# A change to a kernel

A Trainium2 kernel in raw Bass. Each change is traced through the code before it is run; then its result is given, and at the end why.

## The inputs

From the reference program:

~~~python
D_MODEL = 2048
BATCH = 1
SEQ = 256
DEPTH = 2
CHUNK = 64
N_MIXERS = 2
N_FOX = (DEPTH + 1) // 2
N_RWKV = DEPTH // 2
FOX_HEADS = 16
FOX_HEAD_DIM = D_MODEL // FOX_HEADS
Q_BLOCK = 128
RWKV_HEAD_DIM = 64
RWKV_HEADS = D_MODEL // RWKV_HEAD_DIM
DECAY_LORA = 96
AAA_LORA = 96
GATE_LORA = 256
D_FF = 5632
CONV_WIDTH = 3
NORM_EPS = 1e-6
GN_EPS = 64e-5
kernel_name = "hybrid_fox_rwkv7_convffn_adaln"
_drawn_inputs = setup_inputs
def setup_inputs(seed: int = 0) -> dict:
    key = jax.random.key(seed)
    ks = jax.random.split(key, 32)
    D, F, H, N = D_MODEL, D_FF, FOX_HEADS, RWKV_HEAD_DIM
    nrm = lambda k, shape, s: jax.random.normal(k, shape, jnp.float32) * s
    return {
        "x": nrm(ks[0], (BATCH, SEQ, D), 1.0),
        "c": nrm(ks[1], (BATCH, D), 1.0),
        "mod_w": nrm(ks[2], (DEPTH, D, 6 * D), 0.5 * D ** -0.5),
        "mod_b": nrm(ks[3], (DEPTH, 6 * D), 0.01),
        "norm_g": 1.0 + nrm(ks[4], (DEPTH, 4, D), 0.05),
        "fox_w_in": nrm(ks[5], (N_FOX, D, 3 * D + H), D ** -0.5),
        "fox_b_f": jax.random.uniform(ks[6], (N_FOX, H), jnp.float32, 1.0, 5.0),
        "fox_w_out": nrm(ks[7], (N_FOX, D, D), D ** -0.5),
        "rwkv_mu": jax.random.uniform(ks[8], (N_RWKV, 6, D), jnp.float32),
        "rwkv_w0": jax.random.uniform(ks[9], (N_RWKV, D), jnp.float32, -6.0, -1.0),
        "rwkv_w1": nrm(ks[10], (N_RWKV, D, DECAY_LORA), D ** -0.5),
        "rwkv_w2": nrm(ks[11], (N_RWKV, DECAY_LORA, D), 0.1 * DECAY_LORA ** -0.5),
        "rwkv_a0": nrm(ks[12], (N_RWKV, D), 0.1),
        "rwkv_a1": nrm(ks[13], (N_RWKV, D, AAA_LORA), D ** -0.5),
        "rwkv_a2": nrm(ks[14], (N_RWKV, AAA_LORA, D), 0.1 * AAA_LORA ** -0.5),
        "rwkv_g1": nrm(ks[15], (N_RWKV, D, GATE_LORA), D ** -0.5),
        "rwkv_g2": nrm(ks[16], (N_RWKV, GATE_LORA, D), GATE_LORA ** -0.5),
        "rwkv_k_k": 0.85 + nrm(ks[17], (N_RWKV, D), 0.05),
        "rwkv_k_a": 1.0 + nrm(ks[18], (N_RWKV, D), 0.05),
        "rwkv_r_k": nrm(ks[19], (N_RWKV, RWKV_HEADS, N), 0.1),
        "rwkv_w_r": nrm(ks[20], (N_RWKV, D, D), D ** -0.5),
        "rwkv_w_k": nrm(ks[21], (N_RWKV, D, D), D ** -0.5),
        "rwkv_w_v": nrm(ks[22], (N_RWKV, D, D), D ** -0.5),
        "rwkv_w_o": nrm(ks[23], (N_RWKV, D, D), D ** -0.5),
        "rwkv_gn_w": 1.0 + nrm(ks[24], (N_RWKV, D), 0.05),
        "rwkv_gn_b": nrm(ks[25], (N_RWKV, D), 0.01),
        "ffn_w_in": nrm(ks[26], (DEPTH, D, 2 * F), D ** -0.5),
        "ffn_conv_w": nrm(ks[27], (DEPTH, CONV_WIDTH, 2 * F), CONV_WIDTH ** -0.5),
        "ffn_conv_b": nrm(ks[28], (DEPTH, 2 * F), 0.01),
        "ffn_w_out": nrm(ks[29], (DEPTH, F, D), F ** -0.5),
    }
def setup_inputs(seed=0):
    import zlib
    import numpy as np
    out = dict(_drawn_inputs(seed))
    spreads = {}
    factors = {'rwkv_w1': 8.0,
     'rwkv_w2': 8.0,
     'rwkv_a0': 4.289,
     'rwkv_a1': 4.235,
     'rwkv_a2': 4.248,
     'rwkv_gn_w': 4.083,
     'rwkv_gn_b': 8.0,
     'ffn_conv_b': 8.0}
    for name, (base, spread) in spreads.items():
        noise = np.random.default_rng([zlib.crc32(name.encode()), seed]).standard_normal(out[name].shape)
        drawn = base * np.exp(spread * noise) if base else spread * noise
        out[name] = __import__('jax').numpy.asarray(drawn.astype(out[name].dtype))
    for name, factor in factors.items():
        out[name] = (out[name] * factor).astype(out[name].dtype)
    return out
~~~

## The kernel

This version passes the check below. Parts that the changes do not touch are left out, as marked.

~~~python
import math
from contextlib import ExitStack
import numpy as np
import concourse.bass as bass
from concourse import mybir
F32 = mybir.dt.float32
F32R = mybir.dt.float32r
I32 = mybir.dt.int32
ALU = mybir.AluOpType
ACT = mybir.ActivationFunctionType
AX_X = mybir.AxisListType.X
ds = bass.ds
P = 128
D = 2048
S = 256
FF = 5632
KT = D // P
FT = FF // P
TT = S // P
SLAB = 256
NSLAB = D // SLAB
HEADS = 16
GATE_ROWS = 48
# ... lines 24 to 30 stand in the diff
DECAY_RATE = -math.exp(-0.5)
UP_ITERS = FF // SLAB
# ... lines 33 to 39 left out
C_CONVW = 544
C_CONVB = C_CONVW + 6 * 2 * FT
C_ALL = C_CONVB + 2 * 2 * FT
MODT = 96
# ... lines 44 to 50 left out
LEVELS = 6
# ... lines 52 to 69 left out
        lower = (h // m == q // m + 1) & ((q // m) % 2 == 0)
        upper = (q // m == h // m + 1) & ((h // m) % 2 == 0)
# ... lines 72 to 78 left out
    def __init__(self, iters, pattern, early=0, gemv=0):
# ... lines 80 to 82 left out
        self.iters, self.pattern = iters, pattern
# ... lines 84 to 101 left out
    def raw(self, k):
        ring, n = self.place[k]
        return ring * NR + (self.ring0[ring] + n) % NR
# ... lines 105 to 123 left out
    def __init__(self, sem, names, first=""):
        self.sem, self.names, self.first, self.next = sem, names.split(), first.split(), 0
        assert len(set(self.names + self.first)) == len(self.names + self.first), names
    def inc(self, name):
        n = self.next - len(self.first)
        due = self.first[self.next] if n < 0 else self.names[n % len(self.names)]
        assert due == name, (due, name)
        self.next += 1
        return self.sem, 1
    def at(self, name, i=0):
        if name in self.first:
            return self.sem, self.first.index(name) + 1
        return self.sem, i * len(self.names) + (len(self.first) + self.names.index(name) + 1)
# ... lines 137 to 148 left out
def trunk(nc, a, out):
# ... lines 150 to 160 left out
    ph_rkv = [None] + [Phase(4, "W" * 8, early=3) for _ in range(2)]
    ph_chunk = Phase(8, "m" * (KT // 2), gemv=1)
    ph_rwkv_out = Phase(2, "WWWW" + spread(12, KT, "M"), early=4)
    ph_up[1] = Phase(UP_ITERS, "W" * 8, early=4)
    ph_down[1] = Phase(2, "WWWW" + spread(4 * DOWN_PIECES - 4, KT), early=4)
# ... lines 166 to 173 stand in the diff
            return ctx.enter_context(nc.semaphore(name))
        top = nc.sbuf_usable_end
        base = (nc.sbuf_base + 31) // 32 * 32
        O_X = base
        O_XS = O_X + 4 * KT * S
        O_RAW = O_XS + 8 * KT * S
        O_HI = O_RAW + NR * 4096
        O_LO = O_HI + NH * 4096
        O_ACT = O_LO + NH * 4096
        O_SMALL = O_ACT + 8 * FT * S
        def at(name, offset, shape, dt=F32):
            n = 4
            for s in shape[1:]:
                n *= s
            return nc.alloc_sbuf_tensor_at(name, shape, dt, offset=offset), offset + n
        def take(region, name, shape, dt=F32):
            region[0] = (region[0] + 31) // 32 * 32
            t, region[0] = at(name, region[0], shape, dt)
            assert region[0] <= region[1], (name, region)
            return t
        x, _ = at("x", O_X, [P, KT, S])
        xs, _ = at("xs", O_XS, [P, KT, 2, S], F32R)
        y, _ = at("y", O_XS, [P, KT, S])
        sq, _ = at("sq", O_XS + 4 * KT * S, [P, KT, S])
        raw, _ = at("raw", O_RAW, [P, NR, 1024])
        whi, _ = at("whi", O_HI, [P, NH, 4, SLAB], F32R)
        wlo, _ = at("wlo", O_LO, [P, NH, 4, SLAB], F32R)
        act, _ = at("act", O_ACT, [P, FT, 2, S], F32R)
        small = [O_SMALL, top]
        col = take(small, "col", [P, C_ALL])
        con = take(small, "con", [P, K_MAIN])
        mod = take(small, "mod", [P, 2 * MODT])
        cact = take(small, "cact", [P, KT])
        cexp = take(small, "cexp", [P, KT])
        ncol = take(small, "ncol", [P, KT])
# ... lines 209 to 215 stand in the diff
        sqsum, _ = at("sqsum", o_sum_up, [P, 2 * S])
        o_macc = small[0] = (small[0] + 31) // 32 * 32
        o_mfin_up = small[0] = (small[0] + 31) // 32 * 32
        mfin_up = take(small, "mfin_up", [P, 768])
        o_macc = small[0]
        macc = take(small, "macc", [P, 1024])
        mfin = take(small, "mfin", [P, 1024])
        fend = small[0]
        ub, e = at("ub", o_macc, [P, 4, S + 2])
        tb4, _ = at("tb4", o_macc, [P, 4, S])
        vb, e = at("vb", (e + 31) // 32 * 32, [P, 4, S])
        small[0] = max(small[0], e)
# ... lines 228 to 231 left out
        tb8 = take(r, "tb8", [P, 8, S])
# ... lines 233 to 258 left out
        raw2, _ = at("raw2", O_SMALL - NR * 4096, [P, NR, 1024])
        slots = [raw[:, n, :] for n in range(NR)] + [raw2[:, n, :] for n in range(NR)]
        rk, _ = at("rk", O_ACT, [P, KT, 2, S])
        O_V = O_ACT + 8 * KT * S
        O_HB = O_V + 8 * KT * S
        vfm, _ = at("vfm", O_V, [P, KT, S])
# ... lines 265 to 273 left out
        xsb, _ = at("xsb", O_V, [P, KT, 2, S], F32R)
# ... lines 275 to 286 left out
        zsb = take(r1, "zsb", [P, 2, CH, HD])
        lnm = take(r1, "lnm", [P, 2, CH, HD])
# ... lines 289 to 292 left out
        rr, lka, ut, gate, bonv = [], [], [], [], []
# ... lines 294 to 309 left out
        hw0 = take(r, "hw0", [P, 2, KT])
# ... lines 311 to 313 left out
        cst = take(r1, "cst", [P, KT, 32])
        nr8 = take(r1, "nr8", [P, 8])
        sd8 = take(r1, "sd8", [P, 8])
        nrb, _ = at("nrb", o_mfin_up, [P, 8, HD])
        sdb = take(r3, "sdb", [P, 8, HD])
        lw = take(r3, "lw", [P, 4, SLAB])
        rhs_s, _ = at("rhs_s", o_mfin_up + 4 * 8 * HD, [P, 2, HD])
# ... lines 321 to 323 left out
        xout = take(r, "xout", [P, TT, D])
        duo = [ctx.enter_context(nc.psum_tensor(f"ps{b}{b + 1}", [P, 2, 512], F32)) for b in (0, 2)]
# ... lines 326 to 331 stand in the diff
        eps = [con[:, K_EPS:K_EPS + 1], con[:, K_EPS + 1:K_EPS + 2]]
        raw_in = [sem(f"raw_in{n}") for n in range(2 * NR)]
# ... lines 334 to 339 left out
        gemv_out = sem("gemv_out")
# ... lines 341 to 343 left out
        def steps(name, names, first=""):
            return Steps(sem(name), names, first)
        groups = range(4)
# ... lines 347 to 361 stand in the diff
        fg_v = steps("fg_v", "one sel lo z abs min ls neg nhi nlo nparts")
        fx_a = steps("fx_a", "q k v")
        at_pe = steps("at_pe", "s t o")
        at_v = steps("at_v", "sel0 sel1 sm0 sm1 m00 m01 m10 m11 rd d00 d01 d10 d11 p0 p1 lo0 lo1")
        at_a = steps("at_a", "e00 e01 e10 e11 hi0 hi1")
        up = [dict(a1=steps(f"up{n}_a1", "t0 t1 g"), a2=steps(f"up{n}_a2", "t0 t1 hi"),
# ... lines 368 to 376 left out
        hd_pe = steps("hd_pe", "lora lg n2 nx bon")
# ... lines 378 to 383 left out
        pr_v = steps("pr_v", "ub0 arb0 lk0 ub1 arb1 lk1 ln tb "
# ... lines 385 to 394 left out
        mod_w = [feat(a["mod_w"][n]) for n in range(2)]
# ... lines 396 to 425 left out
        def scaled_tile(t):
            return (vb if t // 4 % 2 else tb4)[:, t % 4, :]
# ... lines 428 to 463 left out
        def _(sp):
# ... lines 465 to 540 left out
            def lora_second(i):
                sp.dma_start(lw[0:LORA, 0, :], a["rwkv_w2"][0][:, ds(i * SLAB, SLAB)]).then_inc(lw_in, 16)
                sp.dma_start(lw[0:LORA, 1, :], a["rwkv_a2"][0][:, ds(i * SLAB, SLAB)]).then_inc(lw_in, 16)
                sp.dma_start(lw[:, 2:4, :], a["rwkv_g2"][0].rearrange("(k p) n -> p k n", p=P)[
                    :, :, ds(i * SLAB, SLAB)]).then_inc(lw_in, 16)
            for j in (1, 2):
# ... lines 547 to 549 left out
                if j == 1:
                    sp.wait_ge(*mix_sum.at("sum", 8 * 6 - 1))
                    lora_second(0)
            sp.wait_ge(*norm[2]["a"].at("hi7"))
            sp.dma_start(lvl[:, :, :], a["consts"][:, K_LEVEL:K_LEVEL + LEVELS * P].rearrange(
                "p (l s) -> p l s", l=LEVELS)).then_inc(lvl_in, 16)
            def gemv_pieces(i):
                for k in range(KT // 2):
# ... lines 558 to 578 stand in the diff
            up_pieces(1)
            out_pieces(ph_down[1], w_down[1], DOWN_PIECES, 1, 80)
            for n in range(8):
                sp.wait_ge(*fin_a.at(f"x{n}"))
                cols = slice((n // 2) * 4 * P, (n // 2 + 1) * 4 * P)
                sp.dma_start(out[0].rearrange("(t p) d -> p t d", p=P)[:, n % 2, cols],
                             xout[:, n % 2, cols]).then_inc(out_done, 16)
            sp.wait_ge(out_done, 16 * 8)
        @block.gpsimd
        def _(pool):
            def sum_squares(n):
                o = outp[n]
                for s in range(NSLAB - 1):
                    pool.wait_ge(*o["a"].at("sq", s))
                    src = sq[:, 2 * s:2 * s + 2, :].rearrange("p t s -> p (t s)")
                    if s == 0:
                        pool.tensor_copy(sqsum[:, :], src).then_inc(*o["g"].inc("add"))
# ... lines 596 to 600 left out
            def products(i, q):
                t0, g_ = i * 2, hd_g
# ... lines 603 to 654 left out
        def _(sc):
            def hi(ph, i, w):
                k = ph.w_at[w]
                slot, half = ph.raw(k), ph.half(w)
# ... lines 659 to 661 left out
                sc.activation(whi[:, half, :, :].rearrange("p k n -> p (k n)"), slots[slot],
                              ACT.Copy).then_inc(w_hi, 1)
# ... lines 664 to 670 left out
            def laps(n, body):
                body(0, True)
                with sc.Fori(1, n) as i:
                    body(i, False)
            def x_squares(n, x_ready):
                s = norm[n]
                for g in groups:
                    sc.wait_ge(*x_ready(g))
# ... lines 679 to 685 stand in the diff
                    sc.wait_ge(*s["v"].at(f"t{r_}"))
                    for t in range(2 * r_, 2 * r_ + 2):
                        dst = hb[:, t, 1:S + 1] if n == 2 else xs[:, t, 0, :]
                        last = sc.activation(dst, tb8[:, t % 8, :] if n == 0 else scaled_tile(t), ACT.Identity, bias=shift_col(n, t))
                    last.then_inc(*s["a"].inc(f"hi{r_}"))
            def out_proj(n, ph, per_slab, following=None):
                o = outp[n]
                def low_half(slab):
                    sc.wait_ge(w_used, ph.weight(slab // 4, (slab % 4 + 1) * per_slab - 1))
                    sc.activation(y[:, 2 * slab:2 * slab + 2, :], duo[slab % 2][:, :, S:2 * S],
                                  ACT.Copy).then_inc(*o["a"].inc("b"))
                def squared(slab):
                    sc.wait_ge(*o["u"].at("u", slab))
                    sc.activation(sq[:, 2 * slab:2 * slab + 2, :], y[:, 2 * slab:2 * slab + 2, :],
                                  ACT.Square).then_inc(*o["a"].inc("sq"))
                    if n < 3:
                        if slab == 0:
                            sc.wait_ge(*o["v"].at("gain"))
                        sc.wait_ge(*o["a"].at("sq", slab))
# ... lines 705 to 708 left out
                for slab in range(NSLAB):
                    for q in range(per_slab):
# ... lines 711 to 713 left out
                        done = slab - 1 if behind else slab - 2
                        if q == behind and done >= 0:
                            squared(done)
                if not behind:
                    squared(NSLAB - 2)
                sc.activation(rtab[:, :], eps[0], ACT.Sqrt)
                early(following, 0, 1)
# ... lines 721 to 727 stand in the diff
            sc.activation(cexp[:, :], ps[6][:, 0:KT], ACT.Exp, scale=-1.0).then_inc(*se_a.inc("cexp"))
            sc.dma_start(xtok[:, :, :], a["x"][0].rearrange("(t p) d -> p t d", p=P)).then_inc(x_in, 16)
# ... lines 730 to 941 left out
            def sigmoids(i):
                t0 = i * 2
                sc.wait_ge(*hd_pe.at("lora", i))
                for b, nm in ((1, "sa"), (0, "sw")):
                    for p in range(2):
                        sc.activation(sig[:, b, p, :], ps[4 + b][:, p * S:p * S + S], ACT.Tanh,
                                      bias=hw0[:, b, ds(t0 + p, 1)], scale=0.5).then_inc(*hd_a.inc(f"{nm}{p}"))
            def key_norm(i):
                sc.wait_ge(*hd_pe.at("n2", i))
                sc.activation(nr8[:, :], ps[5][:, 0:8], ACT.Sqrt).then_inc(*hd_a.inc("nrm"))
            def decay_products(i):
                sc.wait_ge(*hd_v.at("cs", i))
                sc.activation(pairs(pcum)[:, :, 1:HD + 1], csum[:, :].rearrange("p (c s) -> p c s", s=HD), ACT.Exp,
                              scale=DECAY_RATE).then_inc(*hd_a.inc("pc"))
                sc.activation(flat(pinv), csum[:, :], ACT.Exp, scale=-DECAY_RATE).then_inc(*hd_a.inc("pinv"))
            def gates(i, q, again):
                sc.wait_ge(*hd_pe.at("lg", i))
                if again:
# ... lines 960 to 966 stand in the diff
                gates(i, q, False)
            def chunk_lap(i, q, prep=True, turn=True, ahead=True):
                n_ = i - 1
                def out(name, bank):
                    if turn:
                        sc.wait_ge(*sc_pe.at(name, n_))
                        sc.activation((rhs_s if name[0] == "r" else sa)[:, :, :].rearrange("p a s -> p (a s)"),
                                      bank[:, 0:2 * HD], ACT.Copy).then_inc(*sc_a.inc(name))
                def tokens_out(name, dst, b):
                    if prep:
                        sc.wait_ge(*pr_pe.at(f"{name}tok", i))
                        sc.activation(dst[q][:, :, :, :].rearrange("p a c s -> p (a c s)"), ps[b][:, :],
                                      ACT.Copy).then_inc(*pr_a.inc(f"{name}t"))
                def z_out(n):
                    if prep:
                        for p in range(2):
                            sc.wait_ge(*pr_pe.at(f"z{n}p{p}", i))
                            sc.activation(zsb[:, p, :, :].rearrange("p c s -> p (c s)"), ps[p][:, 0:S],
                                          ACT.Copy).then_inc(*pr_a.inc(f"z{n}p{p}"))
# ... lines 986 to 993 stand in the diff
                out("sa0", ps[5])
# ... lines 995 to 1002 left out
                if turn:
# ... lines 1004 to 1006 left out
                    sc.activation(flat(yc), ps[6][:, :], ACT.Copy).then_inc(*sc_a.inc("y"))
# ... lines 1008 to 1046 left out
        def _(v):
# ... lines 1048 to 1054 left out
            def adaln(ph, i, m):
# ... lines 1056 to 1068 left out
                v.wait_ge(raw_done, ph.done(i, ph.m_at[m - 1]))
                if kt == KT - 1 and not at_start(i, ph.unit0 + u):
                    v.wait_ge(mod_summed, ph.unit(i, u - 1))
                v.scalar_tensor_tensor(full[:, 0:cols] if kt == KT - 1 else part[:, 0:cols], slots[slot][:, 0:cols],
                                       cact[:, kt:kt + 1], part[:, 0:cols], ALU.mult, ALU.add).then_inc(raw_done, 1)
            def adaln_out(ph, i, u=0):
                n = unit_cols[ph] // P
                v.wait_ge(mod_summed, ph.unit(i, u))
                if ph is ph_first:
                    def both(at_col):
                        return at_col.rearrange("p (b t) -> p b t", b=2)
                    v.tensor_tensor(both(mod[:, 0:2 * KT])[:, :, 4 * u:4 * u + 4], both(pmod[:, 0:n]),
                                    both(col[:, C_MODB:C_MODB + 2 * KT])[:, :, 4 * u:4 * u + 4],
# ... lines 1082 to 1089 stand in the diff
                for c in ph.pattern:
                    if c == "W":
# ... lines 1092 to 1104 left out
                        lo(ph, 0, w)
            def laps(n, body):
# ... lines 1107 to 1117 stand in the diff
                scale = MODT * layer + 3 * KT * which + KT
                v.wait_ge(mod_written, (None, ph_fox_out.unit(1), ph_down[0].unit(1), ph_rwkv_out.unit(1))[n])
                v.scalar_tensor_tensor(gain_in[:, :], mod[:, scale:scale + KT], 1.0,
                                       col[:, C_NORM + 64 * layer + 32 * which:C_NORM + 64 * layer + 32 * which + KT],
                                       ALU.add, ALU.mult).then_inc(*s["v"].inc("gain"))
                v.wait_ge(*s["v"].at("gain"))
                for r_ in range(9):
                    if r_ < 8:
# ... lines 1126 to 1132 stand in the diff
                        v.wait_ge(*s["a"].at(f"hi{r_ - 1}"))
                        for t in range(2 * r_ - 2, 2 * r_):
                            last = v.scalar_tensor_tensor(xs[:, t, 1, :], scaled_tile(t), shift_col(n, t),
# ... lines 1136 to 1142 left out
            def gains(n):
# ... lines 1144 to 1146 left out
                v.wait_ge(mod_written, (ph_fox.unit(6), ph_up[0].unit(0), ph_chunk.unit(7), ph_down[1].unit(1))[n])
                v.tensor_tensor(gain_out[:, :], mod[:, gt:gt + KT], col[:, g0:g0 + KT], ALU.mult).then_inc(
                    *outp[n]["v"].inc("gain"))
            def residual(n, ph, following):
                o = outp[n]
# ... lines 1152 to 1170 stand in the diff
                        v.wait_ge(*o["v"].at(f"t{h}"))
                        v.tensor_tensor(x[:, 4 * h:4 * h + 4, :], x[:, 4 * h:4 * h + 4, :], y[:, 4 * h:4 * h + 4, :],
                                        ALU.add).then_inc(*o["v"].inc(f"x{h}"))
                v.wait_ge(*o["v"].at("x3"))
# ... lines 1175 to 1178 left out
            v.reciprocal(cexp[:, :], cexp[:, :]).then_inc(*se_v.inc("ce"))
# ... lines 1180 to 1196 left out
            def first_scaled(u):
# ... lines 1198 to 1200 left out
                v.scalar_tensor_tensor(gain_in[:, part], mod[:, KT + 4 * u:KT + 4 * u + 4], 1.0,
                                       col[:, C_NORM + 4 * u:C_NORM + 4 * u + 4],
                                       ALU.add, ALU.mult).then_inc(*s["v"].inc(f"gain{u}"))
                v.wait_ge(*s["v"].at(f"gain{u}"))
                for r_ in (2 * u, 2 * u + 1):
# ... lines 1206 to 1212 stand in the diff
                s = norm[0]
                for r_ in (2 * u, 2 * u + 1):
                    v.wait_ge(*s["a"].at(f"hi{r_}"))
                    for t in range(2 * r_, 2 * r_ + 2):
                        last = v.scalar_tensor_tensor(xs[:, t, 1, :], tb8[:, t % 8, :], shift_col(0, t),
                                                      xs[:, t, 0, :].bitcast(F32), ALU.add, ALU.subtract)
                    last.then_inc(*s["v"].inc(f"lo{r_}"))
            def gate_weights():
                v.tensor_copy(oner[:, :], ones[0:GATE_ROWS, :]).then_inc(*fg_v.inc("one"))
# ... lines 1222 to 1473 left out
            v.tensor_copy(cst[:, :, 0], cact[:, :]).then_inc(*pr_v.inc("cst"))
# ... lines 1475 to 1668 left out
        def _(pe):
# ... lines 1670 to 1691 left out
            def paired_tile(ph, q, k, n, w, bank, src):
                kt, half = PIECE_KT * q + k, ph.half(w)
                for m in range(2):
                    pe.matmul(ps[bank + m][:, :], whi[:, half, k, m * P:m * P + P],
                              src[:, kt, :, :].rearrange("p u s -> p (u s)"), start=kt == 0, stop=False,
                              skip_group_check=True)
# ... lines 1698 to 1700 left out
            def paired_slab(ph, i, w0_, bank, src, ready=None, n=4, only=None, between=None):
                for q in range(n) if only is None else only:
                    w = w0_ + q
                    pe.wait_ge(raw_done, ph.done(i, ph.w_at[w]))
                    for k in range(PIECE_KT):
                        if ready and k % 2 == 0 and ready(2 * q + k // 2):
                            pe.wait_ge(*ready(2 * q + k // 2))
# ... lines 1708 to 1711 left out
            def first_rwkv_out(first, count):
                for kt in range(first, first + count):
                    q, k = divmod(kt, PIECE_KT)
                    if k == 0:
                        pe.wait_ge(raw_done, ph_rwkv_out.done(0, ph_rwkv_out.w_at[q]))
                    if kt == KT - 2:
                        pe.wait_ge(*sc_v.ended(8))
                    last = paired_tile(ph_rwkv_out, q, k, 4, q, 0, act)
# ... lines 1720 to 1726 stand in the diff
                    else:
                        pe.wait_ge(raw_done, ph.done(i, ph.m_at[u * KT + KT - 1]))
                    if not at_start(i, ph.unit0 + u):
                        pe.wait_ge(mod_written, ph.unit(i, u - 1))
                full = sums(ph)[1]
                for t in range(n * part // parts, n * (part + 1) // parts):
                    last = pe.matmul(pmod[:, t:t + 1], full[:, t * P:t * P + P], ones[:, 0:1], start=True, stop=True,
# ... lines 1734 to 1746 stand in the diff
                    for s in range(4):
                        if started and i == 0 and s == 0:
                            continue
                        paired_slab(ph, i, s * per_slab, 2 * (s % 2), act, n=per_slab,
                                    ready=(lambda r_: ready if r_ == 2 * per_slab - 2 else None)
                                    if i == 0 and s == 0 else None,
                                    between=(lambda q: adaln_sum(ph, 0, 0, q, 4) if q < 4 else None)
# ... lines 1754 to 1765 stand in the diff
            pe.wait_ge(x_in, 16)
            pe.wait_ge(*se_v.at("cact"))
            for g in range(8):
                if g >= 3:
                    pe.wait_ge(*se_v.at(f"x{g - 3}"))
                for m in range(2):
                    for t in range(TT):
                        last = pe.transpose(ps[4 + g % 3][:, m * S + t * P:m * S + t * P + P],
# ... lines 1774 to 1782 stand in the diff
                pe.wait_ge(*fx_a.at("k", a_))
                pe.wait_ge(*fg_v.at("one"))
                pe.wait_ge(*at_v.at("sel1", a_))
                for h in range(2):
                    for t in range(2):
                        dst = ps[3 + h][:, 0:P] if t == 0 else ps[3 + h][:, P:3 * P]
                        n = P * (t + 1)
                        pe.matmul(dst, qf[:, h, t * P:t * P + P], kf[:, h, 0:n], start=True, stop=False,
                                  skip_group_check=True)
                        last = pe.matmul(dst, oner[:, :], nsel[:, h, 0:n], start=False, stop=True,
                                         skip_group_check=True)
# ... lines 1794 to 1800 left out
            def values(a_):
                pe.wait_ge(*at_v.at("p1", a_))
                pe.wait_ge(*fx_a.at("v", a_))
                for h in range(2):
                    pe.matmul(ps[3 + h][:, 0:S], vt_fox[:, 0, h * P:h * P + P], pt[:, h, 0:S], start=True, stop=False,
                              skip_group_check=True)
# ... lines 1807 to 1809 left out
            def gate_logits(u):
                pe.wait_ge(*fg_v.at("lo"))
                for kt in range(4 * u, 4 * u + 4):
                    for h, (s_, w_) in enumerate(((0, wfh), (1, wfh), (0, wfl))):
                        last = pe.matmul(ps[3][0:GATE_ROWS, 0:S], w_[:, kt, :], xs[:, kt, s_, :],
                                         start=kt == 0 and h == 0, stop=kt == KT - 1 and h == 2)
                if u == 3:
# ... lines 1817 to 1822 stand in the diff
                    slab(ph_first, 0, part, 4, part, xs, tokens=part == 2, only=(u,), step=3)
            def fox_lap(i, first):
                scores(i - 1)
                slab(ph_fox, i - 1, 0, 4, 0, xs,
                     between=None if first else lambda q: adaln_sum(ph_fox, i - 2, 0, q, 3) if q < 3 else None)
# ... lines 1828 to 1876 left out
            def small_mm(dst, lhs, rhs, start=True, stop=True):
                return pe.matmul(dst, lhs, rhs, start=start, stop=stop, skip_group_check=True)
# ... lines 1879 to 1909 left out
            def gemv(i, b):
                if b == 0 and not at_start(i, ph_chunk.unit0):
                    pe.wait_ge(mod_written, ph_chunk.unit(i, -1))
                for k in (2 * b, 2 * b + 1):
                    pe.wait_ge(raw_in[ph_chunk.raw(k)], ph_chunk.landed(i, k))
                waited(pe)
                for k in (2 * b, 2 * b + 1):
# ... lines 1917 to 1925 stand in the diff
                pe.wait_ge(*hd_a.at("sa1", i))
                pe.wait_ge(*hd_g.at("sqk", i))
                compact(ps[5], 0, sqk, hd_pe.inc("n2"))
            def kk_spread(i):
                pe.wait_ge(*hd_v.at("nrc", i))
                waited(pe)
                spread_out(ps[5], nrb, hd_pe.inc("nx"))
            def bonuses(i):
# ... lines 1934 to 1950 stand in the diff
                def turned(name, bank, src, *ready, by=i64):
                    for r_ in ready:
                        pe.wait_ge(*r_)
                    waited(pe)
                    for p in range(2):
                        for c in range(CH):
                            for h in heads:
                                last_ = small_mm(bank[h, (p * CH + c) * HD:(p * CH + c + 1) * HD],
                                                 src[h, p, c * HD:(c + 1) * HD], by[h, :])
                    last_.then_inc(*c_.inc(name))
                def by_kk_r(name, bank, src, p, *ready):
# ... lines 1962 to 1964 left out
                    for c in range(CH):
                        for h in heads:
                            last_ = small_mm(bank[h, c * P:c * P + P], src[h, p, c * HD:(c + 1) * HD],
# ... lines 1968 to 1992 left out
                def state_y(c):
# ... lines 1994 to 1997 left out
                    if c < CH - 1:
                        for p in range(2):
                            for h in heads:
                                dst = ps[4][h, P + p * HD:P + p * HD + HD]
                                small_mm(dst, btok[w][h, p, c, :], sa[h, p, :], True, False)
                                last_ = small_mm(dst, ktok[w][h, p, c, :], vtok[w][h, p, c, :], False, True)
                        last_.then_inc(*sc_pe.inc(f"m{c}"))
                    for p in range(2):
                        for h in heads:
# ... lines 2007 to 2010 left out
                            last_ = small_mm(dst, sa[h, p, :], arb[w][h, p, c, :], False, True)
                    last_.then_inc(*sc_pe.inc(f"y{c}"))
                def z_mm(n):
                    if not prep:
                        return
                    for p in range(2):
                        pe.wait_ge(*(pr_v.at("tb", i) if n == 1 else pr_v.at(f"u{n - 1}p{p}", i)))
# ... lines 2018 to 2028 stand in the diff
                def u_mm(n):
                    if not prep:
                        return
                    for p in range(2):
                        pe.wait_ge(*pr_a.at(f"z{n}p{p}", i))
# ... lines 2034 to 2045 stand in the diff
                if prep:
# ... lines 2047 to 2052 left out
                pe.wait_ge(*pr_v.ended(i))
# ... lines 2054 to 2176 left out
~~~

## The check

Each version is built for the chip and then run in the instruction-level simulator with its race detector on. The run must end, and the outputs must be finite and agree with the reference within bounds. A version can fail by a data race, a semaphore race, a deadlock, NaN or inf, wrong values, a read of memory that it has not written, or a refusal by the build. The simulator fills memory that was never written with NaN and refuses most reads of bytes that still belong to an earlier tile. The race detector takes semaphore waits and drains, with what follows from them, as order. Queue order serves between TensorE's matmuls and transposes, except in the row-tile case below; on another engine it does not order a compute instruction's write after an earlier compute instruction's read, whatever the distance. It also counts as data races, when nothing orders them, two engines on one PSUM bank and 32-partition quadrant, reads included; two matmuls from different row tiles of one tiling mode into one bank and quadrant; and two Pool instructions in which different Q7 cores both read or both write the same 16 partitions, the cores being counted from each operand's start partition. A wait on an engine's compute instruction covers its earlier compute instructions. Most reads of SBUF or PSUM bytes last written under another tensor's name are refused, padding included.

## Change 1, to the kernel above

~~~diff
--- before.py
+++ after.py
@@ -24,7 +24,6 @@
 LORA = 96
 HD = 64
 CH = S // HD
-HB = HD // 2
 NR, NH = 4, 4
 PIECE_KT = 4
 NORM_EPS, GN_EPS = 1e-6, 64e-5
@@ -166,8 +165,6 @@
     unit_cols = {ph_first: 1024, ph_fox: 768, ph_fox_out: 1024, ph_up[0]: 768, ph_down[0]: 1024, ph_chunk: 384, ph_rwkv_out: 1024, ph_down[1]: 1024}
     unit_tile0 = {ph_fox: 32, ph_fox_out: 74, ph_up[0]: 90, ph_down[0]: MODT + 30, ph_chunk: MODT + 40, ph_rwkv_out: MODT + 64,
                   ph_down[1]: MODT + 80}
-    def chunk_tiles(i):
-        return (46 + 2 * i, 2) if not isinstance(i, int) or i < 6 else (58 + 3 * (i - 6), 3)
     ctx = ExitStack()
     with ctx:
         def sem(name):
@@ -209,7 +206,8 @@
         pcol = take(small, "pcol", [P, 4, 2])
         gain_in = take(small, "gain_in", [P, KT])
         gain_out = take(small, "gain_out", [P, KT])
-        rs = take(small, "rs", [P, S])
+        rt = take(small, "rt", [P, TT])
+        rdiag = take(small, "rdiag", [P, TT, P])
         rtab = take(small, "rtab", [P, 1])
         o_sum_up = small[0] = (small[0] + 31) // 32 * 32
         macc_up = take(small, "macc_up", [P, 768])
@@ -326,6 +324,7 @@
         ps = [duo[b // 2][:, b % 2, :] for b in range(4)]
         ps += [ctx.enter_context(nc.psum_tensor(f"ps{b}", [P, 512], F32)) for b in range(4, 8)]
         pmod = ps[7]
+        rs = ps[5][:, 0:S]
         ident, ones, blk = (con[:, k:k + P] for k in (K_ID, K_ONE, K_BLK))
         i64 = con[:, K_I64:K_I64 + HD]
         centred = con[:, K_CEN:K_CEN + HD]
@@ -347,15 +346,15 @@
         se_pe = steps("se_pe", "c x0 x1 x2 x3 x4 x5 x6 x7 rows")
         se_v = steps("se_v", "csum ce cact x0 x1 x2 x3 x4 x5 x6 x7 cols ncol")
         se_a = steps("se_a", "cexp")
-        norm = [dict(v=steps(f"norm{n}_v", ("rinv " if n == 0 else "rinv gain ") + (
+        norm = [dict(v=steps(f"norm{n}_v", ("rinv rd0 rd1 " if n == 0 else "rinv rd0 rd1 gain ") + (
                          " ".join(f"t{r}" for r in range(8)) if n == 2 else
                          " ".join(f"gain{u} t{2 * u} t{2 * u + 1} lo{2 * u} lo{2 * u + 1}" for u in groups) if n == 0 else
                          "t0 " + " ".join(f"t{r + 1} lo{r}" for r in range(7)) + " lo7")),
                      a=steps(f"norm{n}_a", "sq0 sq1 sq2 sq3 root " + " ".join(f"hi{r}" for r in range(8))),
-                     pe=steps(f"norm{n}_pe", "sum")) for n in range(4)]
+                     pe=steps(f"norm{n}_pe", "sum roots")) for n in range(4)]
         outp = [dict(a=steps(f"out{n}_a", "b sq" if n == 3 else "b sq y"), u=steps(f"out{n}_u", "u"), g=steps(f"out{n}_g", "add"),
-                     pe=steps(f"out{n}_pe", "sum"), root=steps(f"out{n}_root", "root"),
-                     v=steps(f"out{n}_v", "gain rinv t0 t1 x0 t2 x1 t3 x2 x3"))
+                     pe=steps(f"out{n}_pe", "sum roots"), root=steps(f"out{n}_root", "root"),
+                     v=steps(f"out{n}_v", "gain rinv rd0 rd1 t0 t1 x0 t2 x1 t3 x2 x3"))
                 for n in range(4)]
         fg_pe = steps("fg_pe", "z")
         fg_a = steps("fg_a", "hi e l")
@@ -558,21 +557,17 @@
                     slot = ph_chunk.raw(k)
                     if not at_start(i, k - NR + 1):
                         sp.wait_ge(gemv_used, i * (KT // 4) + ((k - NR) // 2 + 1))
-                    tile, n = chunk_tiles(i)
-                    sp.dma_start(slots[slot][:, 0:2 * n * P].rearrange("p (k n) -> p k n", k=2),
-                                 mod_w[1][:, 2 * k:2 * k + 2, ds(tile * P, n * P)]).then_inc(raw_in[slot], 16)
+                    sp.dma_start(slots[slot][:, 0:768].rearrange("p (k n) -> p k n", k=2),
+                                 mod_w[1][:, 2 * k:2 * k + 2, ds(i * 384 + 40 * P, 384)]).then_inc(raw_in[slot], 16)
             sp.wait_ge(w_used, ph_rkv[2].weight(3, 7))
             for i in range(2):
                 sp.wait_ge(*hd_pe.at("lg", i))
                 lora_second(i + 1)
                 gemv_pieces(i)
-            with sp.Fori(2, ph_chunk.iters - 2) as i:
+            with sp.Fori(2, ph_chunk.iters - 1) as i:
                 sp.wait_ge(*hd_pe.at("lg", i))
                 lora_second(i + 1)
                 gemv_pieces(i)
-            sp.wait_ge(*hd_pe.at("lg", ph_chunk.iters - 2))
-            lora_second(ph_chunk.iters - 1)
-            gemv_pieces(ph_chunk.iters - 2)
             gemv_pieces(ph_chunk.iters - 1)
             sp.wait_ge(gemv_used, ph_chunk.iters * KT // 4)
             out_pieces(ph_rwkv_out, w_o, 4, 1, 64)
@@ -679,7 +674,7 @@
                     sc.activation(sq[:, 4 * g:4 * g + 4, :], x[:, 4 * g:4 * g + 4, :], ACT.Square).then_inc(
                         *s["a"].inc(f"sq{g}"))
                 sc.wait_ge(*s["pe"].at("sum"))
-                sc.activation(rs[:, :], ps[3][:, 0:S], ACT.Sqrt, bias=eps[0], scale=1.0 / D).then_inc(*s["a"].inc("root"))
+                sc.activation(rt[:, :], ps[3][:, 0:TT], ACT.Sqrt, bias=eps[0], scale=1.0 / D).then_inc(*s["a"].inc("root"))
             def x_hi(n, which=range(8)):
                 s = norm[n]
                 for r_ in which:
@@ -721,7 +716,7 @@
                 low_half(NSLAB - 1)
                 squared(NSLAB - 1)
                 sc.wait_ge(*o["pe"].at("sum"))
-                sc.activation(rs[:, :], ps[4][:, 0:S], ACT.Sqrt, bias=eps[0], scale=1.0 / D).then_inc(
+                sc.activation(rt[:, :], ps[4][:, 0:TT], ACT.Sqrt, bias=eps[0], scale=1.0 / D).then_inc(
                     *o["root"].inc("root"))
                 early(following, 2, 3)
             sc.wait_ge(*se_pe.at("c"))
@@ -960,7 +955,7 @@
                     sc.wait_ge(*sc_v.at("o", i - 2))
                 sc.activation(flat(gate[q]), ps[6][:, :], ACT.Copy).then_inc(*hd_a.inc("gate"))
             def chunk_head(i, q):
-                sc.wait_ge(*pr_v.at("hw0"))
+                sc.wait_ge(*pr_v.at("pone"))
                 sigmoids(i)
                 key_norm(i)
                 decay_products(i)
@@ -986,8 +981,7 @@
                 def gemv_result():
                     if prep:
                         sc.wait_ge(gemv_used, i * (KT // 4) + KT // 4)
-                        n = chunk_tiles(i)[1] * P
-                        sc.activation(mfin[:, 0:n], ps[7][:, 0:n], ACT.Copy).then_inc(gemv_out, 1)
+                        sc.activation(mfin[:, 0:384], ps[7][:, 0:384], ACT.Copy).then_inc(gemv_out, 1)
                 tokens_out("v", vtok, 1)
                 out("rhs0", ps[4])
                 tokens_out("b", btok, 2)
@@ -1082,8 +1076,6 @@
                                     ALU.add).then_inc(mod_written, 1)
                     return
                 t = i * (n * ph.units) + (unit_tile0[ph] + u * n)
-                if ph is ph_chunk:
-                    t, n = MODT + chunk_tiles(i)[0], chunk_tiles(i)[1]
                 v.tensor_tensor(mod[:, ds(t, n)], pmod[:, 0:n], col[:, ds(t + C_MODB, n)], ALU.add).then_inc(mod_written, 1)
             def pieces(ph, i, hooks=None, w0=0, n=None):
                 w, m, last = -w0, 0, n or ph.nw
@@ -1107,11 +1099,17 @@
                 body(0, True)
                 with v.Fori(1, n) as i:
                     body(i, False)
+            def inverse_roots(steps_, spread_done):
+                v.reciprocal(rt[:, :], rt[:, :]).then_inc(*steps_.inc("rinv"))
+                v.wait_ge(*steps_.at("rinv"))
+                for t in range(TT):
+                    v.tensor_scalar(rdiag[:, t, :], ident, rt[:, t:t + 1], None, ALU.mult).then_inc(
+                        *steps_.inc(f"rd{t}"))
+                v.wait_ge(*spread_done)
             def x_root(n):
                 s = norm[n]
                 v.wait_ge(*s["a"].at("root"))
-                v.reciprocal(rs[:, :], rs[:, :]).then_inc(*s["v"].inc("rinv"))
-                v.wait_ge(*s["v"].at("rinv"))
+                inverse_roots(s["v"], s["pe"].at("roots"))
             def x_norm(n):
                 s = norm[n]
                 layer, which = divmod(n, 2)
@@ -1126,7 +1124,7 @@
                         if r_ >= 4:
                             v.wait_ge(*(s["a"].at(f"hi{r_ - 4}") if n == 2 else s["v"].at(f"lo{r_ - 4}")))
                         for t in range(2 * r_, 2 * r_ + 2):
-                            last = v.scalar_tensor_tensor(scaled_tile(t), x[:, t, :], gain_in[:, t:t + 1], rs[:, :],
+                            last = v.scalar_tensor_tensor(scaled_tile(t), x[:, t, :], gain_in[:, t:t + 1], rs,
                                                           ALU.mult, ALU.mult)
                         last.then_inc(*s["v"].inc(f"t{r_}"))
                     if r_ >= 1 and n != 2:
@@ -1152,19 +1150,18 @@
                 if n < 3:
                     v.wait_ge(*o["a"].at("y", NSLAB - 1))
                 v.wait_ge(*o["root"].at("root"))
-                v.reciprocal(rs[:, :], rs[:, :]).then_inc(*o["v"].inc("rinv"))
-                v.wait_ge(*o["v"].at("rinv"))
+                inverse_roots(o["v"], o["pe"].at("roots"))
                 if n < 3:
                     adaln_out(ph, 1, 0)
                 for g in range(5):
                     if g < 4 and n == 3:
                         for t in range(4 * g, 4 * g + 4):
-                            last = v.scalar_tensor_tensor(y[:, t, :], y[:, t, :], gain_out[:, t:t + 1], rs[:, :],
+                            last = v.scalar_tensor_tensor(y[:, t, :], y[:, t, :], gain_out[:, t:t + 1], rs,
                                                           ALU.mult, ALU.mult)
                         last.then_inc(*o["v"].inc(f"t{g}"))
                     elif g < 4:
                         v.tensor_tensor(y[:, 4 * g:4 * g + 4, :], y[:, 4 * g:4 * g + 4, :],
-                                        rs[:, :].unsqueeze(1).broadcast_to([P, 4, S]), ALU.mult).then_inc(
+                                        rs.unsqueeze(1).broadcast_to([P, 4, S]), ALU.mult).then_inc(
                                             *o["v"].inc(f"t{g}"))
                     if g:
                         h = g - 1
@@ -1206,7 +1203,7 @@
                     if r_ >= 4:
                         v.wait_ge(*s["v"].at(f"lo{r_ - 4}"))
                     for t in range(2 * r_, 2 * r_ + 2):
-                        last = v.scalar_tensor_tensor(tb8[:, t % 8, :], x[:, t, :], gain_in[:, t:t + 1], rs[:, :],
+                        last = v.scalar_tensor_tensor(tb8[:, t % 8, :], x[:, t, :], gain_in[:, t:t + 1], rs,
                                                       ALU.mult, ALU.mult)
                     last.then_inc(*s["v"].inc(f"t{r_}"))
             def first_lo(u):
@@ -1720,7 +1717,7 @@
                     if k == PIECE_KT - 1:
                         last.then_inc(w_used, 1)
             def adaln_sum(ph, i, u=0, part=0, parts=1):
-                n = chunk_tiles(i)[1] if ph is ph_chunk else unit_cols[ph] // P
+                n = unit_cols[ph] // P
                 if part == 0:
                     if ph is ph_chunk:
                         pe.wait_ge(gemv_out, i + 1)
@@ -1734,13 +1731,26 @@
                                      skip_group_check=True)
                 if part == parts - 1:
                     last.then_inc(mod_summed, 1)
+            def token_sums(bank, tile, first, end):
+                for t in range(TT):
+                    last = pe.matmul(bank[:, t:t + 1], tile[:, t * P:t * P + P], ones[:, 0:1], start=first and t == 0,
+                                     stop=end, skip_group_check=True)
+                return last
+            def inverse_roots(ready, done):
+                for t in range(TT):
+                    pe.wait_ge(*ready.at(f"rd{t}"))
+                    last = pe.matmul(ps[5][:, t * P:t * P + P], ones, rdiag[:, t, :], start=True, stop=True,
+                                     skip_group_check=True)
+                last.then_inc(*done.inc("roots"))
             def x_sum(n):
                 s = norm[n]
                 for t in range(KT):
                     if t % 4 == 0:
                         pe.wait_ge(*s["a"].at(f"sq{t // 4}"))
-                    last = pe.matmul(ps[3][:, 0:S], ones, sq[:, t, :], start=t == 0, stop=t == KT - 1)
+                    last = token_sums(ps[3], sq[:, t, :], t == 0, t == KT - 1)
                 last.then_inc(*s["pe"].inc("sum"))
+                if n:
+                    inverse_roots(s["v"], s["pe"])
             def out_proj(n, ph, per_slab, ready, started=False):
                 o = outp[n]
                 for i in range(2):
@@ -1754,12 +1764,14 @@
                                     if i == 1 and s == 0 else None)
                 pe.wait_ge(*o["g"].at("add", NSLAB - 2))
                 for m in range(2):
-                    pe.matmul(ps[4][:, 0:S], ones, sqsum[:, m * S:m * S + S], start=m == 0, stop=False)
+                    token_sums(ps[4], sqsum[:, m * S:m * S + S], m == 0, False)
                 pe.wait_ge(*o["a"].at("sq", NSLAB - 1))
                 for m in range(2):
-                    last = pe.matmul(ps[4][:, 0:S], ones, sq[:, KT - 2 + m, :], start=False, stop=m == 1)
+                    last = token_sums(ps[4], sq[:, KT - 2 + m, :], False, m == 1)
                 last.then_inc(*o["pe"].inc("sum"))
-                adaln_sum(ph, 1, 0)
+                adaln_sum(ph, 1, 0, 0, 2)
+                inverse_roots(o["v"], o["pe"])
+                adaln_sum(ph, 1, 0, 1, 2)
             pe.wait_ge(const_in, 16)
             pe.wait_ge(c_in, 16)
             pe.transpose(ps[6][:, 0:KT], ctok[:, :], ident[0:KT, 0:KT]).then_inc(*se_pe.inc("c"))
@@ -1774,9 +1786,10 @@
                                             xtok[:, t, (2 * g + m) * P:(2 * g + m) * P + P], ident)
                 last.then_inc(*se_pe.inc(f"x{g}"))
             x_sum(0)
-            pe.wait_ge(*norm[0]["a"].at("root"))
             pe.wait_ge(rows_in, 16 * (NROWS))
             for b, n in enumerate(ROW_COUNTS):
+                if b == 12:
+                    pe.wait_ge(*norm[0]["a"].at("root"))
                 last = pe.transpose(ps[b // 4][:, (b % 4) * P:(b % 4) * P + n], crow[0:n, b, :], ident[0:n, 0:n])
             last.then_inc(*se_pe.inc("rows"))
             def scores(a_):
@@ -1817,6 +1830,8 @@
                     last.then_inc(*fg_pe.inc("z"))
             for u in groups:
                 adaln_sum(ph_first, 0, u)
+                if u == 0:
+                    inverse_roots(norm[0]["v"], norm[0]["pe"])
                 pe.wait_ge(*norm[0]["v"].at(f"lo{2 * u + 1}"))
                 gate_logits(u)
                 for part in range(3):
@@ -1917,9 +1932,8 @@
                     for e in range(2):
                         kt = 2 * k + e
                         g = kt % 4
-                        n = chunk_tiles(i)[1] * P
-                        last = pe.matmul(ps[7][32 * g:32 * g + 32, 0:n], cst[:, kt, :],
-                                         slots[ph_chunk.raw(k)][:, n * e:n * e + n], start=b == 0, stop=b == 3,
+                        last = pe.matmul(ps[7][32 * g:32 * g + 32, 0:384], cst[:, kt, :],
+                                         slots[ph_chunk.raw(k)][:, 384 * e:384 * e + 384], start=b == 0, stop=b == 3,
                                          skip_group_check=True, tile_position=(0, 32 * g))
                 last.then_inc(gemv_used, 1)
             def kk_norms(i):
@@ -1934,17 +1948,12 @@
                 pe.wait_ge(*hd_g.at("rk1", i))
                 pe.wait_ge(*hd_v.at("kkn", i))
                 wide(ps[5], dec, hd_pe.inc("bon"))
-            def keep_busy(n):
-                for _ in range(n):
-                    pe.matmul(ps[7][:, 0:P], ident, ones, start=True, stop=True, skip_group_check=True)
             def chunk_head(i, q):
+                pe.wait_ge(*pr_v.at("pone"))
                 loras(i)
                 lora_gate(i, False)
                 kk_norms(i)
-                pe.wait_ge(*pr_v.at("pone"))
-                keep_busy(12)
                 kk_spread(i)
-                keep_busy(3)
                 bonuses(i)
             def chunk_lap(i, q, prep=True, turn=True, ahead=True):
                 c_, n_, w = pr_pe, i - 1, 1 - q
@@ -2018,11 +2027,6 @@
                         waited(pe)
                         for c in range(CH):
                             for h in heads:
-                                if n == LEVELS - 1:
-                                    lower = slice(h.start + HB, h.stop)
-                                    last_ = small_mm(ps[p][h.start:h.start + HB, c * HD + HB:(c + 1) * HD],
-                                                     lnm[lower, p, c, 0:HB], ut[q][lower, p, c, 0, HB:HD])
-                                    continue
                                 last_ = small_mm(ps[p][h, c * HD:(c + 1) * HD], lnm[h, p, c, :],
                                                  ut[q][h, p, c, 0, :])
                         last_.then_inc(*c_.inc(f"z{n}p{p}"))
@@ -2034,12 +2038,8 @@
                         waited(pe)
                         for c in range(CH):
                             for h in heads:
-                                if n == LEVELS - 1:
-                                    upper = slice(h.start, h.start + HB)
-                                    last_ = small_mm(ps[2 + p][upper, c * P + HB:c * P + HD], ut[q][upper, p, c, 1, 0:HB],
-                                                     zsb[upper, p, c, HB:HD])
-                                else:
-                                    small_mm(ps[2 + p][h, c * P:c * P + HD], ut[q][h, p, c, 1, :], zsb[h, p, c, :])
+                                last_ = small_mm(ps[2 + p][h, c * P:c * P + HD], ut[q][h, p, c, 1, :], zsb[h, p, c, :])
+                                if n < LEVELS - 1:
                                     last_ = small_mm(ps[2 + p][h, c * P + HD:(c + 1) * P], zsb[h, p, c, :],
                                                      ut[q][h, p, c, 1, :])
                         last_.then_inc(*c_.inc(f"u{n}p{p}"))
~~~

### Trace

1. The hunks, in order.
- `HB` and `chunk_tiles` go. `ph_chunk` takes 3 tiles a lap, base `MODT + 40`.
- SBUF `rs [P,S]` is replaced by `rt [P,TT]` and `rdiag [P,TT,P]`. `rs` becomes `ps[5][:, 0:S]`.
- Steps gain `rd0 rd1` (DVE) and `roots` (PE), for norms and outputs.
- SP: the gemv DMA is a fixed 384 columns, and the `Fori` runs to `iters - 1`.
- ACT: both Sqrt activations write `rt` from `[:, 0:TT]`. `chunk_head` waits for `pone`, and `mfin` copies 384 columns.
- DVE: `inverse_roots` does reciprocal, two diagonal products, then a wait for `roots`. The consumers read PSUM `rs`.
- PE: `token_sums`, `inverse_roots`, a split `adaln_sum(ph, 1, 0)` in `out_proj`, and the root wait moved to `b == 12`.
- PE: `keep_busy` and the half-size last level of z and u are removed, and the `pone` wait moves up.

2. Chunk tiles. Lap i loads columns `i * 384 + 40 * P` of layer 1. Lap 0 gives tiles 40 to 42, lap 3 gives 49 to 51, lap 7 gives 61 to 63. `adaln_out` has `t = i * 3 + MODT + 40`, the same tiles. `ph_rwkv_out` begins at `MODT + 64`, so there is no gap. `ph_down[0]` writes MODT+30 to 45, so tiles 40 to 45 are computed twice from the same weights, with the same value. A slot uses 768 of 1024 columns. SP issues laps 0 and 1, 2 to 6, then 7, with `lora_second` 1 to 7. This closes.

3. Token sums. `token_sums` puts `tile[:, t*P:...]` as stationary against a ones column, so partition j of column t holds the sum of squares of token t·128+j. `start=first and t == 0` clears the bank's bits once. Column 1 then finds its bit clear and overwrites; later tiles add. The Trainium skill's PSUM page describes `first_mm` clearing bits over the whole bank in just this way, and the columns are disjoint. ACT reads two columns, both written. This closes.

4. Diagonal and spread. DVE takes the reciprocal of `rt`, waits `rinv`, then writes `ident * rt[:, t]` into `rdiag`. PE waits `rd{t}` and forms `ones.T @ diag`, which gives every partition the token's root. Is `rdiag` rewritten while PE still reads it? DVE's `v.wait_ge(*spread_done)` waits for `roots`, on the last of PE's two matmuls, before any later DVE write. That closes. Each reader of `rs` has one PSUM tensor input beside SBUF `x` or `y`, within the one-PSUM-input limit for VectorE.

5. Norm 0. PE transposes x into `ps[4 + g % 3]`, so bank 5 takes g = 1, 4, 7. The evacuations are the DVE `x{g}` steps, and the spread waits for DVE `rd0`. Row transposes with b < 12 go to banks 0 to 2, away from bank 3, so the root wait is needed only from b = 12. PE runs `adaln_sum(ph_first, 0, 0)` before the spread. Whether DVE computes unit 0 before `x_root(0)` is in left-out lines and is not decided here.

6. Norms 1 to 3. PE's `x_sum` issues the sums, then waits for `rd0`. ACT needs only `sum`, and DVE's `x_root` needs only `root` to reach `rd0` and `rd1`. The chain is PE sum, ACT root, DVE rd, PE roots, DVE, with no return edge in the printed lines. Which banks the following slabs use while DVE reads bank 5 is left out for the up phase.

7. Output projections. PE's new order is: sums with `sum`, `adaln_sum(ph, 1, 0, 0, 2)`, then `inverse_roots` waiting `rd0` and `rd1`, then `adaln_sum(ph, 1, 0, 1, 2)`. Only the last part increments: `if part == parts - 1: last.then_inc(mod_summed, 1)`. So `mod_summed` for unit 1 now comes after PE has waited for DVE's `rd1`. Does DVE ever need that unit before `rd1`?

8. For n < 3, `residual` runs `inverse_roots(o["v"], ...)` and only then `if n < 3: adaln_out(ph, 1, 0)`. DVE issues `rinv`, `rd0`, `rd1`, waits `roots`, then waits `mod_summed`. PE supplies `roots` and then part 1. The gain waits for n = 0, 1, 2 name `ph_fox.unit(6)`, `ph_up[0].unit(0)` and `ph_chunk.unit(7)`, earlier phases. These three close.

9. For n = 3 the phase is `ph_down[1]`. Its units begin at `MODT + 80`, 8 tiles a lap for two laps: tiles MODT+80 to MODT+95, the last 16 tiles of layer 1, which the n = 3 gain waits for. `gains(3)` has `v.wait_ge(mod_written, (..., ph_down[1].unit(1))[n])`, so it needs the second lap's unit. That count comes from `adaln_out(ph_down[1], 1, 0)`, which begins `v.wait_ge(mod_summed, ph.unit(i, u))`. Printed `residual` calls it after the roots only for n < 3, so the n = 3 call stands elsewhere, in left-out lines.

10. Can that call, or the gain, come after `rd1` on DVE? The step list is `"gain rinv rd0 rd1 t0 ..."`, and `Steps.inc` asserts `due == name`. DVE therefore emits the n = 3 `gain` before `rinv`, and `gain` sits behind the `mod_written` wait in `gains`. `adaln_out` is itself a DVE instruction, so it must stand before `gain`, or DVE would wait on its own later work. The forced DVE order is: wait `mod_summed` unit 1, add, wait `mod_written` unit 1, `gain`, `rinv`, `rd0`, `rd1`.

11. PE against that order. PE does part 0 of unit 1 (tiles 0 to 3) with no increment, then `pe.wait_ge(*ready.at("rd0"))`. DVE's `rd0` is behind its wait for `mod_summed` of unit 1. PE's increment is on tile 7, behind the wait for `rd0`. Could another increment fill `mod_summed`? The `between` call `adaln_sum(ph, 0, 0, q, 4)` increments unit 0 only, and no other printed call serves lap 1 of this phase. Before the change one unbroken `adaln_sum(ph, 1, 0)` incremented without any DVE root, so gain could proceed. The cycle is now closed: PE waits on DVE and DVE waits on PE, on every schedule.

12. Remaining places. `last_` at the final u level sits on the first matmul, which is issued at every level, so the increment exists. The last z and u levels now use full 64-row operands; `lnm`, `zsb` and `ut` are the buffers the lower levels use. With `keep_busy` gone, bank 7 loses scratch writes only. The earlier `pone` waits on PE and ACT rest on DVE lines left out.

13. Weighing. The certain fault is the cycle at the last output projection between `rd0` and `mod_summed`. The bank 5 users in the up phase and DVE's place for `x_root(0)` stay open, but no printed line shows either failing, and a misplaced `x_root(0)` would also hang. The forecast is that the run stops near its end with PE and DVE waiting on each other.

Verdict before the run: it deadlocks (chance of passing: 4 in 100).

### Result

The version deadlocked.

~~~text
DeadlockException: Deadlock detected!
simulate(): machine quiescent with 50 timeline(s) still parked — deadlock:
  core 0 I-10587: parked on SemWait { wait: SyncWait { sync_type: semaphore, id: 111, ant_name: Some("mod_summed"), wait_mode: sem_ge_imm, wait_value: Some(33), wait_reg: None }, receive_overhead_ns: 7 }
  core 0 I-2326: parked on SemWait { wait: SyncWait { sync_type: semaphore, id: 210, ant_name: Some("fin_a"), wait_mode: sem_ge_imm, wait_value: Some(1), wait_reg: None }, receive_overhead_ns: 0 }
  core 0 I-23487: parked on SemWait { wait: SyncWait { sync_type: semaphore, id: 161, ant_name: Some("out3_v"), wait_mode: sem_ge_imm, wait_value: Some(3), wait_reg: None }, receive_overhead_ns: 29 }
[cut]
~~~

## Trying a fix

Step 11 found this cycle. The wait for `mod_summed` at 33 is DVE's, on unit 1 of `ph_down[1]`. The wait for `out3_v` at 3 is PE's, on `rd0`, the third name. `fin_a` at 1 is SP's output wait, downstream. The message is cut.

~~~diff
--- before.py
+++ after.py
@@ -1770,7 +1770,8 @@
                     last = token_sums(ps[4], sq[:, KT - 2 + m, :], False, m == 1)
                 last.then_inc(*o["pe"].inc("sum"))
-                adaln_sum(ph, 1, 0, 0, 2)
+                adaln_sum(ph, 1, 0, 0, 2 if n < 3 else 1)
                 inverse_roots(o["v"], o["pe"])
-                adaln_sum(ph, 1, 0, 1, 2)
+                if n < 3:
+                    adaln_sum(ph, 1, 0, 1, 2)
             pe.wait_ge(const_in, 16)
             pe.wait_ge(c_in, 16)
~~~

For n = 3 the one part covers all eight tiles and increments `mod_summed` before PE waits for `rd0`, so DVE can reach `gain` and the roots. The increment count stays the same, and n < 3 keeps the split that already ran. The remaining risk is in left-out final code: the last transposes may use bank 5 while DVE still reads `rs` there, which the deadlock would have hidden. Chance of passing: 85 in 100.

The patched version passed the check.

The pass confirms that the cycle was the fault and that it hid no second one in the simulator, so the forecast's doubt about bank 5, a guess at left-out lines, did not come true; the patched version was not run on a chip. The patch cures the fault. It gives up the split around the spread for n = 3. Calling `inverse_roots` after both parts for every n is another place.

## Why change 1 failed

An engine issues its waits in program order, so an increment placed behind a wait cannot come before what that wait needs. Before the change `adaln_sum(ph, 1, 0)` ran whole, and PE's `out_proj` waited for no DVE root.

A chip would hang too (not run): the code's waits form the cycle, and the Trainium skill's page on hangs names an unsatisfiable set of semaphore waits as a cause.

The trace in hindsight. Steps 7 to 11 decided it, and they hold. The place of the n = 3 `adaln_out` call in steps 9 and 10 rested on left-out lines, inferred from the step order. The wait for 33 agrees with it, since the units of the phases add up to 4+7+2+6+2+8+2+2 = 33.

The pass of the patched version settles, for the simulator, the doubts of steps 5, 6 and 12: DVE's place for `x_root(0)`, the bank 5 users in the up phase, and the earlier `pone` waits.

To carry over. When a change splits a block of matmuls around a new wait, find which half carries the semaphore increment, and for every caller check whether the awaited engine needs that increment first; here the call with n = 3 needed the increment before the roots, while the calls with n < 3 did not, because DVE runs the roots there before it waits for the increment.
